# A change to a kernel

A Trainium2 kernel in Tile. Each change is traced through the code before it is run; then its result is given, and at the end why.

## The inputs

From the reference program:

~~~python
D_MODEL = 2048
BATCH = 1
SEQ = 256
DEPTH = 2
N_A_LAYERS = DEPTH // 2
N_B_LAYERS = DEPTH - N_A_LAYERS
SSM_GROUP = 16
SSM_GROUPS = D_MODEL // SSM_GROUP
SSM_STATE = 64
SCAN_CHUNK = 128
DT_MIN = 1e-3
DT_MAX = 1e-1
HEAD_DIM = 128
N_HEADS = D_MODEL // (2 * HEAD_DIM)
D_FF = 4 * D_MODEL
ROPE_THETA = 10000.0
Q_BLOCK = 128
EPS = 1e-6
LAMBDA_STD = 0.1
kernel_name = 's5_diffattn_yoco_hybrid'
_drawn_inputs = setup_inputs
def setup_inputs(seed: int = 0) -> dict:
    key = jax.random.key(seed)
    ks = jax.random.split(key, 32)
    f32 = jnp.float32
    D, G, N, P = D_MODEL, SSM_GROUPS, SSM_STATE, SSM_GROUP
    def nrm(k, shape, std):
        return jax.random.normal(k, shape, f32) * std
    def gain(k, shape):
        return 1.0 + 0.02 * jax.random.normal(k, shape, f32)
    n_idx = jnp.arange(N, dtype=f32)
    return {
        'x': jax.random.normal(ks[0], (BATCH, SEQ, D), f32),
        'mix_pre_g': gain(ks[1], (DEPTH, D)),
        'mix_post_g': gain(ks[2], (DEPTH, D)),
        'mlp_pre_g': gain(ks[3], (DEPTH, D)),
        'mlp_post_g': gain(ks[4], (DEPTH, D)),
        'ssm_w_in': nrm(ks[5], (N_A_LAYERS, D, D), D ** -0.5),
        'ssm_a_re': -0.5 + 0.01 * jax.random.normal(ks[6], (N_A_LAYERS, G, N), f32),
        'ssm_a_im': math.pi * n_idx + 0.01 * jax.random.normal(ks[7], (N_A_LAYERS, G, N), f32),
        'ssm_log_dt': jax.random.uniform(ks[8], (N_A_LAYERS, G), f32, math.log(DT_MIN), math.log(DT_MAX)),
        'ssm_b_re': nrm(ks[9], (N_A_LAYERS, G, N, P), (0.5 / P) ** 0.5),
        'ssm_b_im': nrm(ks[10], (N_A_LAYERS, G, N, P), (0.5 / P) ** 0.5),
        'ssm_c_re': nrm(ks[11], (N_A_LAYERS, G, P, N), (0.5 / N) ** 0.5),
        'ssm_c_im': nrm(ks[12], (N_A_LAYERS, G, P, N), (0.5 / N) ** 0.5),
        'ssm_d': nrm(ks[13], (N_A_LAYERS, D), 1.0),
        'ssm_w_glu': nrm(ks[14], (N_A_LAYERS, D, 2 * D), D ** -0.5),
        'kv_norm_g': gain(ks[15], (D,)),
        'w_kv': nrm(ks[16], (D, 2 * D), D ** -0.5),
        'attn_w_q': nrm(ks[17], (N_B_LAYERS, D, D), D ** -0.5),
        'lam_q1': nrm(ks[18], (N_B_LAYERS, HEAD_DIM), LAMBDA_STD),
        'lam_k1': nrm(ks[19], (N_B_LAYERS, HEAD_DIM), LAMBDA_STD),
        'lam_q2': nrm(ks[20], (N_B_LAYERS, HEAD_DIM), LAMBDA_STD),
        'lam_k2': nrm(ks[21], (N_B_LAYERS, HEAD_DIM), LAMBDA_STD),
        'attn_subln_g': gain(ks[22], (N_B_LAYERS, 2 * HEAD_DIM)),
        'attn_w_o': nrm(ks[23], (N_B_LAYERS, D, D), D ** -0.5),
        'mlp_w_up': nrm(ks[24], (DEPTH, D, D_FF), D ** -0.5),
        'mlp_w_down': nrm(ks[25], (DEPTH, D_FF, D), D_FF ** -0.5),
    }
def setup_inputs(seed=0):
    import zlib
    import numpy as np
    out = dict(_drawn_inputs(seed))
    spreads = {}
    factors = {'mix_pre_g': 3.195,
     'mix_post_g': 2.824,
     'mlp_pre_g': 3.263,
     'mlp_post_g': 3.559,
     'ssm_a_re': 8.0,
     'kv_norm_g': 4.644,
     'lam_k1': 8.0,
     'lam_q2': 8.0,
     'attn_subln_g': 6.137}
    for name, (base, spread) in spreads.items():
        noise = np.random.default_rng([zlib.crc32(name.encode()), seed]).standard_normal(out[name].shape)
        drawn = base * np.exp(spread * noise) if base else spread * noise
        out[name] = __import__('jax').numpy.asarray(drawn.astype(out[name].dtype))
    for name, factor in factors.items():
        out[name] = (out[name] * factor).astype(out[name].dtype)
    return out
~~~

## The kernel

This version passes the check below. Parts that the changes do not touch are left out, as marked.

~~~python
import math
from contextlib import ExitStack
import numpy as np
import concourse.bass as bass
import concourse.tile as tile
from concourse import mybir
from concourse.masks import make_identity
F32 = mybir.dt.float32
F32R = mybir.dt.float32r
I32 = mybir.dt.int32
AF = mybir.ActivationFunctionType
ALU = mybir.AluOpType
AX = mybir.AxisListType
PSUM = bass.MemoryType.PSUM
DRAM = bass.MemoryType.DRAM
MUL, ADD, SUB, MAX, MIN = ALU.mult, ALU.add, ALU.subtract, ALU.max, ALU.min
N32 = 20
FINE = 512
NFINE = 6
GRP = 4
NADD = 5
GRPK = 2
ORDER = "P0 W W W W P1 W W W W D0 P2 D1 P3 W W W W D2 P4 D3 P5 W W W W D4 P6 D5 P7 D6 D7"
P = 128
D = 2048
L = 256
NT = D // P
G = 128
NS = 64
SG = 16
NH = 8
HD = 128
EPS = 1e-6
ROUND = 12582912.0
LAMBDA_INIT = 0.8 - 0.6 * math.exp(-0.3)
(G_MIXPRE0, G_MIXPOST0, G_MLPPRE0, G_MLPPOST0, G_MIXPRE1, G_MIXPOST1, G_MLPPRE1, G_MLPPOST1, G_KV) = range(9)
def trunk(tc, io, stop=None):
    nc = tc.nc
    V, S, T, GP = nc.vector, nc.scalar, nc.tensor, nc.gpsimd
    DMA = nc.sync
    cnt = [0]
    def nm(s):
        cnt[0] += 1
        return f"{s}_{cnt[0]}"
    def bc(ap, axis, n):
        a = ap.unsqueeze(axis)
        sh = list(a.shape)
        sh[axis] = n
        return a.broadcast_to(sh)
    def dview(ap, offset, dims):
        return bass.AP(ap.tensor, ap.offset + offset, dims)
    ctx = ExitStack()
    def pool(name, **kw):
        return ctx.enter_context(tc.tile_pool(name=name, **kw))
    cons = pool("cons", bufs=1)
    pg = pool("pg", bufs=4, space=PSUM)
    pm = pool("pm", bufs=4, space=PSUM)
    def gbank():
        return pg.tile([P, 512], F32, name=nm("gb"), tag="g")
    def mbank():
        return pm.tile([P, 512], F32, name=nm("mb"), tag="m")
    ident = cons.tile([P, P], F32, name="ident")
    ones = cons.tile([P, P], F32, name="ones")
    gains = cons.tile([P, 9 * NT + 2], F32, name="gains")
    eps = cons.tile([P, 1], F32, name="eps")
    h = cons.tile([P, NT, L], F32, name="h")
    y = cons.tile([P, NT, L], F32, name="y")
    xa = cons.tile([P, NT // 2, 2 * L], F32R, name="xa")
    make_identity(nc, ident)
    V.memset(ones, 1.0)
    V.memset(eps, EPS)
    def gain(which, dt):
        return gains[:, which * NT + dt : which * NT + dt + 1]
    class Slots:
        def __init__(self):
            self.pools, self.n = {}, 0
        def set(self, name, p, k):
            if k:
                self.pools[name] = (p, k)
            else:
                self.pools.pop(name, None)
            self.n = 0
        def next(self):
            order = [p for p, k in self.pools.values() for _ in range(k)]
            self.n += 1
            return order[(self.n - 1) % len(order)]
    raws, splits = Slots(), Slots()
    raws.set("main", pool("wr", bufs=2), 2)
    fine = [0]
    pinned = []
    mark = [None, None]
    def pin(skip, n):
        pinned[:] = [()] * skip + [[i.ins for i in mark]] * n
    def chunk(dram, split=True):
        raw = raws.next().tile([P, 2048], F32, name=nm("raw"), tag="raw")
        DMA.dma_start(raw, dram)
        if not split:
            return raw
        p = splits.next()
        hi = p.tile([P, 2048], F32R, name=nm("whi"), tag="whi")
        lo = p.tile([P, 2048], F32R, name=nm("wlo"), tag="wlo")
        n = 2048
        if fine[0] > 0:
            fine[0] -= 1
            n = FINE
        with ExitStack() as es:
            pin = pinned.pop(0) if pinned else ()
            for i in pin:
                es.enter_context(tc.issue_after(i))
            for c in range(0, 2048, n):
                S.copy(hi[:, c : c + n], raw[:, c : c + n])
                V.tensor_tensor(lo[:, c : c + n], raw[:, c : c + n], hi[:, c : c + n].bitcast(F32), op=SUB)
        return hi, lo
    late = {}
    def tmp(tag, n=L, bufs=None, pool_=None):
        return (pool_ or late["small"]).tile([P, n], F32, name=nm(tag), tag=tag, bufs=bufs)
    class Moving:
        def __init__(self, a, b):
            self.p = (a, b)
        def both(self, kt):
            return self.p[kt // 8][:, kt % 8, :]
        def hi(self, kt):
            return self.p[kt // 8][:, kt % 8, 0:L]
        def lo(self, kt):
            return self.p[kt // 8][:, kt % 8, L : 2 * L]
    def split_to(dst, dt, src):
        mark[0] = S.copy(dst.hi(dt), src)
        mark[1] = V.tensor_tensor(dst.lo(dt), src, dst.hi(dt).bitcast(F32), op=SUB)
    def gemm_b(jobs, x, kts, group=1, tail=1):
        i = 0
        while i < len(jobs):
            n = group if i == 0 else 1
            cur = jobs[i : i + n]
            one = [i + j >= len(jobs) - tail for j in range(len(cur))]
            i += n
            ws = [j[0]() for j in cur]
            pss = [gbank() for _ in cur]
            nk = len(kts)
            for ki, kt in enumerate(kts):
                for (hi, lo, off), ps, o in zip(ws, pss, one):
                    c = slice(off + ki * P, off + ki * P + P)
                    f, l = ki == 0, ki == nk - 1
                    if o:
                        T.matmul(ps[:, 0:L], hi[:, c], x.hi(kt), start=f, stop=False)
                        T.matmul(ps[:, 0:L], hi[:, c], x.lo(kt), start=False, stop=False)
                        T.matmul(ps[:, 0:L], lo[:, c], x.hi(kt), start=False, stop=l)
                    else:
                        T.matmul(ps, hi[:, c], x.both(kt), start=f, stop=False)
                        T.matmul(ps[:, L : 2 * L], lo[:, c], x.hi(kt), start=False, stop=l)
            for j, ps, o in zip(cur, pss, one):
                j[1]((ps, None if o else cross(ps)))
    def added(acc, out, other=None):
        ps, cr = acc
        if cr is None and other is None:
            S.copy(out, ps[:, 0:L])
        elif cr is None:
            V.tensor_tensor(out, ps[:, 0:L], other, op=ADD)
        elif other is None:
            V.tensor_tensor(out, ps[:, 0:L], cr, op=ADD)
        else:
            V.tensor_tensor(out, other, cr, op=ADD)
            V.tensor_tensor(out, out, ps[:, 0:L], op=ADD)
    def gemm_f32(jobs, x, nk):
        for get, ev in jobs:
            w, off = get()
            ps = gbank()
            for kt in range(nk):
                T.matmul(ps[:, 0:L], w[:, off + kt * P : off + kt * P + P], x[:, kt, :], start=(kt == 0), stop=(kt == nk - 1))
            ev((ps, None))
    def cross(ps):
        cr = tmp("cr", bufs=2)
        S.copy(cr, ps[:, L : 2 * L])
        return cr
    class SumSq:
        def __init__(self):
            self.acc = self.last = None
        def add(self, src):
            if self.last is not None:
                if self.acc is None:
                    self.acc = self.last
                else:
                    if self.acc.name.startswith("ssq_"):
                        old, self.acc = self.acc, tmp("acc_ssq", bufs=1)
                    else:
                        old = self.acc
                    mark[1] = V.tensor_tensor(self.acc, old, self.last, op=ADD)
            self.last = tmp("ssq", bufs=4)
            mark[0] = S.activation(self.last, src, AF.Square)
        def mean_eps(self, n):
            ps = mbank()
            T.matmul(ps[:, 0:L], ones, self.acc, start=True, stop=False)
            T.matmul(ps[:, 0:L], ones, self.last, start=False, stop=True)
            return ps[:, 0:L], 1.0 / n
    class SumSqPE:
        def __init__(self):
            self.q, self.n = [], 0
            self.ps = mbank()
        def add(self, src):
            sq = tmp("ssq", bufs=4)
            S.activation(sq, src, AF.Square)
            self.q.append(sq)
            if len(self.q) == 4:
                for j, sq in enumerate(self.q):
                    T.matmul(self.ps[32 * j : 32 * j + 32, 0:L], ones[:, 0:32], sq, start=(self.n == 0), stop=(self.n == 3), tile_position=(0, 32 * j))
                self.q = []
                self.n += 1
        def mean_eps(self, n):
            s4 = tmp("n1", bufs=1, pool_=late["p"])
            S.copy(s4, self.ps[:, 0:L])
            ps = mbank()
            T.matmul(ps[:, 0:L], ones, s4, start=True, stop=True)
            return ps[:, 0:L], 1.0 / (32 * n)
    def rstd_of(sums):
        ps, scale = sums
        sd = tmp("n1", bufs=1, pool_=late["p"])
        S.activation(sd, ps, AF.Sqrt, bias=eps, scale=scale)
        r = tmp("rst", bufs=2, pool_=late["p"])
        V.reciprocal(r, sd)
        return r
    def rvar_of(sums):
        ps, scale = sums
        ms = tmp("n1", bufs=1, pool_=late["p"])
        V.tensor_scalar(ms, ps, scale, EPS, op0=MUL, op1=ADD)
        r = tmp("rst", bufs=2, pool_=late["p"])
        V.reciprocal(r, ms)
        return r
    def finish(gpost, r):
        banks = []
        for i in range(NADD):
            ps = mbank() if i < 2 else gbank()
            T.matmul(ps, ident, h[:, 2 * i : 2 * i + 2, :].rearrange("p j t -> p (j t)"), start=True, stop=False)
            banks.append(ps)
        for i in range(NT // 2):
            hv = h[:, 2 * i : 2 * i + 2, :]
            for dt in (2 * i, 2 * i + 1):
                V.scalar_tensor_tensor(y[:, dt, :], y[:, dt, :], gain(gpost, dt), r, op0=MUL, op1=MUL)
            yv = y[:, 2 * i : 2 * i + 2, :]
            if i >= len(banks):
                V.tensor_tensor(hv, hv, yv, op=ADD)
            else:
                T.matmul(banks[i], ident, yv.rearrange("p j t -> p (j t)"), start=False, stop=True)
                S.copy(hv, banks[i].rearrange("p (j t) -> p j t", t=L))
            DMA.dma_start(io["out"][2 * i * P : 2 * i * P + 2 * P, :].rearrange("(j p) t -> p j t", p=P), hv)
    def post_norm(ss, gpost, outs):
        fine[0] = NFINE
        r = rstd_of(ss.mean_eps(D))
        if outs is None:
            return finish(gpost, r)
        ss2 = SumSqPE()
        for dt in range(NT):
            t = tmp("t", bufs=2)
            V.scalar_tensor_tensor(t, y[:, dt, :], gain(gpost, dt), r, op0=MUL, op1=MUL)
            V.tensor_tensor(h[:, dt, :], h[:, dt, :], t, op=ADD)
            for dst, gpre in outs[:1]:
                pre(dst, dt, gpre)
            ss2.add(h[:, dt, :])
        return ss2
    def pre(dst, dt, gpre):
        S.activation(dst.hi(dt), h[:, dt, :], AF.Copy, scale=gain(gpre, dt))
        V.scalar_tensor_tensor(dst.lo(dt), h[:, dt, :], gain(gpre, dt), dst.hi(dt).bitcast(F32), op0=MUL, op1=SUB)
    def s5():
        right = ExitStack()
        def rp(name, **kw):
            return right.enter_context(tc.tile_pool(name=name, side="right", **kw))
        tb = rp("tb", bufs=1)
        dr = rp("dr", bufs=1, space=DRAM)
        rot_scr = dr.tile([P, 2, 64, 32], F32, name="rot_scr")
        T1 = tb.tile([P, 9, G], F32, name="T1")
        T2 = tb.tile([P, 9, G], F32, name="T2")
        rho_n = tb.tile([P, 64], F32, name="rho_n")
        AR = tb.tile([P, 8, G], F32, name="AR")
        AI = tb.tile([P, 8, G], F32, name="AI")
        dd = tb.tile([P, 32, 2, SG], F32, name="dd")
        sg = ExitStack()
        ps_ = sg.enter_context(tc.tile_pool(name="sg", bufs=1, side="right", reuse_waits="tile"))
        def st(n=NS, tag=None):
            return ps_.tile([P, n], F32, name=nm("st"), tag=tag or nm("stt"))
        are, aim, ldt = st(), st(), st(1)
        DMA.dma_start(ldt, io["log_dt"])
        DMA.dma_start(aim, io["a_im"])
        DMA.dma_start(are, io["a_re"])
        DMA.dma_start(gains, io["gains"])
        xg = h
        w_first = []
        for q in range(4):
            parts = 4 if q == 0 else 1
            if q < 2:
                w = raws.next().tile([P, 2048], F32, name=nm("raw"), tag="raw")
                w_first.append(w)
            for i in range(parts):
                n = 4 // parts
                k0 = 4 * q + n * i
                DMA.dma_start(xg[:, k0 : k0 + n, :], io["xP"][:, k0 * L : (k0 + n) * L].rearrange("p (k t) -> p k t", t=L))
                if q < 2:
                    c = slice(512 * n * i, 512 * n * (i + 1))
                    DMA.dma_start(w[:, c], io["w_in"][q][:, c])
            for dt in range(4 * q, 4 * q + 4):
                S.activation(xg[:, dt, :], xg[:, dt, :], AF.Copy, scale=gain(G_MIXPRE0, dt))
        def tt(o, a, b, op):
            V.tensor_tensor(o, a, b, op=op)
            return o
        def exp_acc(x, n):
            xc, t, kf, r, q, s = (st(n) for _ in range(6))
            V.tensor_scalar(xc, x, -87.0, 88.0, op0=MAX, op1=MIN)
            V.tensor_scalar(t, xc, 1.4426950408889634, ROUND + 127.0, op0=MUL, op1=ADD)
            V.tensor_scalar(kf, t, ROUND + 127.0, None, op0=SUB)
# ... lines 307 to 314 left out
        step = exp_acc(ldt, 1)
        lre = st()
        V.tensor_scalar(lre, are, -1e-4, None, op0=MIN)
        ex, th = st(), st()
        V.tensor_scalar(ex, lre, step, None, op0=MUL)
        V.tensor_scalar(th, aim, step, None, op0=MUL)
        mag = exp_acc(ex, NS)
        t, kf, r = st(), st(), st()
        V.tensor_scalar(t, th, 1.0 / (2 * math.pi), ROUND, op0=MUL, op1=ADD)
        V.tensor_scalar(kf, t, ROUND, None, op0=SUB)
# ... lines 325 to 329 left out
        V.tensor_scalar(r, r, 0.5, None, op0=MUL)
# ... lines 331 to 335 left out
        V.scalar_tensor_tensor(sn, sn, 1.0, r, op0=ADD, op1=MUL)
# ... lines 337 to 339 left out
        V.tensor_scalar(cs, cs, 1.0, None, op0=ADD)
# ... lines 341 to 343 left out
        V.scalar_tensor_tensor(ui, sn, 2.0, cs, op0=MUL, op1=MUL)
        pw = ps_.tile([P, 9, 2, NS], F32, name="pw")
# ... lines 346 to 349 left out
        sa = ps_.tile([P, 9, NS], F32, name="sa")
        sb = ps_.tile([P, 9, NS], F32, name="sb")
        def cmul(o_re, o_im, ar, ai, br, bi, n):
            a, b = sa[:, 0:n, :], sb[:, 0:n, :]
            tt(a, ar, br, MUL)
            tt(b, ai, bi, MUL)
            tt(o_re, a, b, SUB)
            tt(a, ar, bi, MUL)
            tt(b, ai, br, MUL)
            tt(o_im, a, b, ADD)
        for src, n in ((1, 1), (2, 2), (4, 4)):
# ... lines 361 to 365 left out
        nai = ps_.tile([P, 8, NS], F32, name="nai")
        V.tensor_scalar(nai, pw[:, 0:8, 1, :], -1.0, None, op0=MUL)
        par = ps_.tile([P, 8, 2, 2, NS], F32, name="par")
# ... lines 369 to 392 left out
        Bt = ps_.tile([P, 9, 3, NS], F32, name="Bt")
# ... lines 394 to 408 left out
        for k in range(3):
# ... lines 410 to 419 left out
            else:
                u8 = ps_.tile([P, 3, 2, NS], F32, name="u8")
# ... lines 422 to 425 left out
        ps = mbank()
        for i in range(3):
            T.transpose(ps[:, i * P : i * P + P], u8[:, i].rearrange("p r n -> p (r n)"), ident)
        up = ps_.tile([P, 5, 2, 64], F32, name="up")
        for hf in range(2):
            q = slice(64 * hf, 64 * hf + 64)
            v = ps[q, 0 : 3 * P].rearrange("p (i j h) -> p i j h", i=3, h=2)
            S.copy(up[q, 0, :, :], v[:, 0:2, :, hf])
            S.copy(rho_n[q, :], v[:, 2, :, hf])
        rot = ps_.tile([P, 2, 64, 32], F32, name="rot")
        ra = ps_.tile([P, 64, 16], F32, name="ra")
        rb = ps_.tile([P, 64, 16], F32, name="rb")
        V.memset(rot[:, 0, :, 0:1], 1.0)
        V.memset(rot[:, 1, :, 0:1], 0.0)
        for k in range(5):
            n = 1 << k
            Ur, Ui = up[:, k, 0, :], up[:, k, 1, :]
            if k < 4:
                s1, s2 = st(tag="sq1"), st(tag="sq2")
                tt(s1, Ur, Ur, MUL)
                tt(s2, Ui, Ui, MUL)
# ... lines 447 to 458 left out
        pat = ps_.tile([P, 2, SG], F32, name="pat")
        dskip = ps_.tile([P, 32, SG], F32, name="dskip")
        for j in range(4):
            o = 32 * j
            S.copy(pat[o : o + 32, 0, :], ident[o : o + 32, o + 16 : o + 32])
            S.copy(pat[o : o + 32, 1, :], ident[o : o + 32, o : o + 16])
            DMA.dma_start(dskip[o : o + 32], dview(io["d_skip"], j * SG, [[0, 32], [4 * SG, 32], [1, SG]]))
        V.tensor_tensor(dd, bc(dskip, 2, 2), bc(pat, 1, 32), op=MUL)
        sg.close()
        z32 = rp("z32", bufs=1).tile([P, 8, L], F32, name="z32")
        uns = ExitStack()
        un = uns.enter_context(tc.tile_pool(name="un", bufs=2, side="right", reuse_waits="tile"))
        rho_t = [un.tile([P, 2, 8, 32], F32, name=nm("rho"), tag=f"rho{i}", bufs=1) for i in range(2)]
        STt = [un.tile([P, 2, 2, 4, 32], F32, name=nm("STt"), tag=f"ST{i}", bufs=1) for i in range(2)]
        for i in range(2):
            V.memset(rho_t[i][:, :, :, 0:1], 0.0)
            V.memset(STt[i][:, :, :, :, 0:1], 0.0)
        Mt = [un.tile([P, 16, 8, SG], F32, name=nm("M"), tag=f"M{i}", bufs=1) for i in range(2)]
        E01 = [un.tile([P, 16, 3, SG], F32, name=nm("E01"), tag=f"E01{i}", bufs=1) for i in range(2)]
        for i in range(2):
            GP.memset(Mt[i], 0.0)
            GP.memset(E01[i][:, :, 0, :], 0.0)
        def ut(tag, shape, bufs=None):
            return un.tile([P] + list(shape), F32, name=nm(tag), tag=tag, bufs=bufs)
        us = {}
        z2 = Moving(xa, None)
        rstd_tok = tb.tile([P, 2], F32, name="rstd_tok")
        def token_stats():
            for e in range(2):
                xt = y[:, 8 * e : 8 * e + 8, :].rearrange("p a b -> p (a b)")
                DMA.dma_start(xt, io["x_tok"][:, e * D : e * D + D])
                S.activation(xt, xt, AF.Square, accum_out=rstd_tok[:, e : e + 1])
            V.tensor_scalar(rstd_tok, rstd_tok, 1.0 / D, EPS, op0=MUL, op1=ADD)
            S.activation(rstd_tok, rstd_tok, AF.Sqrt)
            V.reciprocal(rstd_tok, rstd_tok)
        def w_in_block(b):
            u = ut("u", [2, 512], bufs=1)
            pss = [gbank(), gbank()]
            for kq in range(4):
                w = w_first[kq] if b == 0 and kq < 2 else chunk(io["w_in"][b * 4 + kq], split=False)
                for k4 in range(4):
                    kt = 4 * kq + k4
# ... lines 501 to 507 left out
            for e in range(2):
                S.activation(u[:, e, :], pss[e], AF.Copy, scale=rstd_tok[:, e : e + 1])
            for q in range(2):
                V.transpose(Vb[:, 16 * q : 16 * q + 16, :], u[:, :, 256 * q : 256 * q + 256].rearrange("p e (g q) -> p g e q", q=SG))
            us[b] = Vb
            yield
        held = {}
        def prep(hh):
# ... lines 516 to 523 left out
            for jj in range(2):
# ... lines 525 to 532 left out
                E = ut("E", [8, P], bufs=3)
# ... lines 534 to 539 left out
                F = ut("F", [8, 9, SG], bufs=4)
# ... lines 541 to 554 left out
            M = Mt[par]
# ... lines 556 to 560 left out
        def data(hh):
            b, half = divmod(hh, 2)
            par = hh % 2
            Es, Fs, M = held.pop(hh)
            Vh = us[b][:, 16 * half : 16 * half + 16, :]
            pst = mbank()
            for jj in range(2):
                for g4 in range(4):
                    for ri in range(2):
                        for gh in range(2):
                            g = 2 * g4 + gh
                            o = (2 * jj + ri) * P + 32 * g4
                            T.matmul(pst[64 * gh : 64 * gh + 64, o : o + 32], Es[jj][:, g, 64 * ri : 64 * ri + 64],
                                Vh[:, 8 * jj + g, :], start=True, stop=True, tile_position=(0, 64 * gh))
            rt = ut("rt", [2, 8, 32], bufs=2)
            r0 = rot_scr[:, :, 8 * hh : 8 * hh + 8, :]
            nc.gpsimd.dma_start(rt, r0)
            cosT, sinT = (rt[:, i].rearrange("p (j g) c -> p j (g c)", j=2) for i in range(2))
            rho = rho_t[par]
            S.copy(rho[:, :, :, 1:32], bc(bc(rho_n[:, 8 * hh : 8 * hh + 8], 1, 2), 3, 31))
            t1 = ut("t1", [2, 2, P], bufs=1)
            t2 = ut("t2", [2, 2, P], bufs=1)
            pv = pst.rearrange("p (j r x) -> p j r x", j=2, r=2)
            V.tensor_tensor(t1, pv, bc(cosT, 2, 2), op=MUL)
            V.tensor_tensor(t2, pv, bc(sinT, 2, 2), op=MUL)
            zt_ = ut("z", [2, 2, P], bufs=1)
            V.tensor_tensor(zt_[:, 0], t1[:, :, 0, :], t2[:, :, 1, :], op=ADD)
            V.tensor_tensor(zt_[:, 1], t1[:, :, 1, :], t2[:, :, 0, :], op=SUB)
            zf = zt_.rearrange("p r j x -> p (r j x)")
            V.tensor_tensor_scan(zf, rho.rearrange("p r g c -> p (r g c)"), zf, 0.0, op0=MUL, op1=ADD)
            zv = zt_.rearrange("p r j x -> p j r x")
            V.tensor_tensor(t1, zv, bc(cosT, 2, 2), op=MUL)
            V.tensor_tensor(t2, zv, bc(sinT, 2, 2), op=MUL)
            ST = STt[par]
            t1v = t1.rearrange("p j r (g c) -> p j r g c", c=32)
            t2v = t2.rearrange("p j r (g c) -> p j r g c", c=32)
            for gh in range(2):
                q = slice(64 * gh, 64 * gh + 64)
                V.tensor_tensor(ST[0:64, :, gh, :, 1:32], t1v[q, :, 0, :, 0:31], t2v[q, :, 1, :, 0:31], op=SUB)
                V.tensor_tensor(ST[64:128, :, gh, :, 1:32], t1v[q, :, 1, :, 0:31], t2v[q, :, 0, :, 0:31], op=ADD)
            psy = mbank()
            for jj in range(2):
                for gh in range(2):
                    outs = [psy[32 * i : 32 * i + 32, (2 * jj + gh) * P : (2 * jj + gh) * P + P] for i in range(4)]
                    for g4 in range(4):
                        gl = 8 * jj + 2 * g4 + gh
                        T.matmul(outs[g4], Vh[:, gl, :], M[:, gl].rearrange("p t q -> p (t q)"), start=True, stop=False, tile_position=(0, 32 * g4))
                    for g4 in range(4):
                        f = Fs[jj][:, 2 * g4 + gh, 1:9, :].rearrange("p d q -> p (d q)")
                        T.matmul(outs[g4], ST[:, jj, gh, g4, :], f, start=False, stop=True, tile_position=(0, 32 * g4))
            yT = ut("yT", [2, 8, 32], bufs=1)
            for jj in range(2):
                V.transpose(yT[:, jj], psy[:, jj * 256 : jj * 256 + 256].rearrange("p (h t q) -> p t h q", h=2, q=SG))
            yf = yT.rearrange("p j t c -> p j (t c)")
            if hh < 4:
                S.activation(z32[:, 2 * hh : 2 * hh + 2, :], yf, AF.Gelu_apprx_tanh)
            else:
                S.activation(yf, yf, AF.Gelu_apprx_tanh)
                for jj in range(2):
                    split_to(z2, 2 * (hh - 4) + jj, yf[:, jj])
        acc_v, acc_g = y, h
        def glu_half(kh, ss):
            jobs = []
            for i in range(NT):
                box = {}
                def get(half, i=i, box=box):
                    if not box:
                        sp = kh == 1 or 2 * i >= N32
                        w = chunk(io["w_glu"][kh * NT + i], split=sp)
                        box["w"] = w if sp else (w,)
                    return box["w"] + (1024 * half,)
                def ev_first(ps, acc, i=i):
                    added(ps, acc[:, i, :])
                def ev_g(ps, i=i, box=box):
                    t = box["g"] = tmp("t", bufs=2)
                    added(ps, t, acc_g[:, i, :])
                    S.activation(t, t, AF.Sigmoid)
                    if i == NT - 1:
                        S.activation(rstd_tok[:, 0:1], t[:, 0:1], AF.Sqrt)
                def ev_v(ps, i=i, box=box):
                    t = tmp("t", bufs=2)
                    added(ps, t, acc_v[:, i, :])
                    o = y[:, i, :].rearrange("p (c t) -> p t c", t=8)
                    V.tensor_tensor(o, t.rearrange("p (t c) -> p t c", c=32), box["g"].rearrange("p (t c) -> p t c", c=32), op=MUL)
                    ss.add(y[:, i, :])
                    if i % 4 == 3:
                        q = i // 4
                        DMA.dma_start(h[:, 4 * q : 4 * q + 4, :], io["xN"][:, 4 * q * L : (4 * q + 4) * L].rearrange("p (k t) -> p k t", k=4))
                if kh == 0:
                    jobs.append((lambda f=get: f(0), lambda ps, f=ev_first: f(ps, acc_v)))
                    jobs.append((lambda f=get: f(1), lambda ps, f=ev_first: f(ps, acc_g)))
                else:
                    jobs.append((lambda f=get: f(1), ev_g))
                    jobs.append((lambda f=get: f(0), ev_v))
            if kh == 0:
                gemm_f32(jobs[:N32], z32, 8)
                raws.set("gx", gx, 2)
                splits.set("gx", gx, 2)
                for dt in range(8):
                    split_to(z1, dt, z32[:, dt, :])
                gemm_b(jobs[N32:], z1, list(range(8)))
            else:
                gemm_b(jobs, z2, list(range(8)), tail=6)
        from itertools import chain
        ws = chain(*(w_in_block(b) for b in range(4)))
        for o in ORDER.split():
            if o == "W":
                next(ws)
            elif o[0] == "P":
                prep(int(o[1]))
            else:
                data(int(o[1]))
        uns.close()
        late["small"] = pool("small", bufs=2)
        splits.set("main", pool("wa", bufs=2), 2)
        late["p"] = pool("late", bufs=2)
        late["xb"] = late["p"].tile([P, NT // 2, 2 * L], F32R, name="xb", bufs=1)
        z1 = Moving(late["xb"], None)
        gx = rp("gx", bufs=2, reuse_waits="tile")
        glu_half(0, None)
        ss = SumSq()
        glu_half(1, ss)
        raws.set("gx", None, 0)
        splits.set("gx", None, 0)
        right.close()
        return ss
    def mlp(layer, x, a, r2_of, ss_out, group):
        for f in range(4):
            jobs = []
            for i in range(NT):
                def get(i=i, f=f):
                    return chunk(io[f"w_up{layer}"][f * NT + i]) + (0,)
                def ev(ps, i=i):
                    t = tmp("t", bufs=2)
                    if ps[1] is None:
                        src = ps[0][:, 0:L]
                        V.scalar_tensor_tensor(t, src, 0.0, r2_of(), op0=MAX, op1=MUL)
                        V.scalar_tensor_tensor(t, src, 0.0, t, op0=MAX, op1=MUL)
                    else:
                        added(ps, t)
                        V.scalar_tensor_tensor(t, t, 0.0, t, op0=MAX, op1=MUL)
                        V.tensor_tensor(t, t, r2_of(), op=MUL)
                    split_to(a, i, t)
                jobs.append((get, ev))
            gemm_b(jobs, x, list(range(NT)), group=group if f == 0 else 1)
            pin(1, 1)
            jobs = []
            for i in range(NT):
                def get(i=i, f=f):
                    return chunk(io[f"w_down{layer}"][f * NT + i]) + (0,)
                def ev(ps, i=i, f=f):
                    added(ps, y[:, i, :], y[:, i, :] if f else None)
                    if f == 3:
                        ss_out.add(y[:, i, :])
                jobs.append((get, ev))
            fine[0] = max(fine[0], 6)
            gemm_b(jobs, a, list(range(NT)))
            if f == 3:
                pin(2, 1)
    class Rope:
        def __init__(self, ss):
            self.ss = ss
            self.t = late["p"].tile([P, 2, L], F32, name="rope", bufs=1)
            DMA.dma_start(self.t, io["rope"].rearrange("p (i t) -> p i t", i=2))
            self.tok = None
        def ready(self):
            if self.tok is None:
                r = rstd_of(self.ss.mean_eps(D))
                self.cs, self.sn = self.t[:, 0, :], self.t[:, 1, :]
                V.tensor_tensor(self.cs, self.cs, r, op=MUL)
                V.tensor_tensor(self.sn, self.sn, r, op=MUL)
                ps = mbank()
                for i in range(2):
                    T.transpose(ps[:, i * P : i * P + P], r[:, i * P : i * P + P], ident)
                self.tok = late["p"].tile([P, 2], F32, name="rtok", bufs=1)
                S.copy(self.tok, ps[:, 0 : 2 * P].rearrange("p (a b) -> p a b", b=P)[:, :, 0])
        def evac(self, acc, dst):
            self.ready()
            t = tmp("t", bufs=2)
            added(acc, t)
            m = tmp("t", bufs=2)
            V.tensor_tensor(m[0:64], t[64:128], self.sn[64:128], op=MUL)
            V.tensor_tensor(m[64:128], t[0:64], self.sn[0:64], op=MUL)
            V.tensor_tensor(t, t, self.cs, op=MUL)
            V.tensor_tensor(dst, t, m, op=ADD)
    def k_jobs(rope, kT):
        return [
            (lambda i=i: chunk(io["w_k"][i]) + (0,), lambda acc, i=i: rope.evac(acc, kT[:, i, :]))
            for i in range(NT)
        ]
    def attention(rope, kT, xkv, xq, o_s, pa):
        mask = pa.tile([P, P], F32, name="mask", bufs=1)
        lamv = pa.tile([P, 4, HD], F32, name="lamv", tag="osq", bufs=1)
        DMA.dma_start(mask, io["mask"])
        DMA.dma_start(lamv, dview(io["lamv"], 0, [[0, P], [HD, 4], [1, HD]]))
        d1 = pa.tile([P, 2], F32, name="d1", bufs=1)
        lp = pa.tile([P, 2, HD], F32, name="lp", tag="oo", bufs=2)
        V.tensor_tensor(lp, lamv[:, 0:2, :], lamv[:, 2:4, :], op=MUL)
        V.reduce_sum(d1, lp, axis=AX.X)
        S.activation(d1, d1, AF.Exp)
        lam = pa.tile([P, 1], F32, name="lam", bufs=1)
        V.scalar_tensor_tensor(lam, d1[:, 0:1], LAMBDA_INIT, d1[:, 1:2], op0=ADD, op1=SUB)
        gsub = pa.tile([P, 2], F32, name="gsub", bufs=1)
# ... lines 764 to 766 left out
        scale = HD ** -0.5
        qts, pTs = {}, {}
        pend = []
        def softmax(hd):
            pr = []
            for m in range(2):
# ... lines 773 to 777 left out
                if m == 0:
                    s = pTs[hd] = pa.tile([P, 3 * P], F32, name=nm("pT"), tag=f"pT{hd}", bufs=1)
# ... lines 780 to 800 left out
        def turn(hd, s1):
            pt = mbank()
            for i in range(3):
                T.transpose(pt[:, i * P : i * P + P], s1[:, i * P : i * P + P], ident)
            S.copy(s1, pt[:, 0 : 3 * P])
        def output(hd, v):
            pT = pTs[hd]
            po = mbank()
            for et in range(2):
                c = slice((hd % 2) * L + et * P, (hd % 2) * L + et * P + P)
                T.matmul(po[:, et * L : et * L + L], v[:, 0, c], pT[:, 0:L], start=True, stop=False)
                T.matmul(po[:, et * L + P : et * L + L], v[:, 1, c], pT[:, L : 3 * P], start=False, stop=True)
            sq = tmp("osq", n=512, bufs=1, pool_=pa)
            S.activation(sq, po, AF.Square)
            pn = mbank()
            for et in range(2):
                T.matmul(pn[:, 0:L], ones, sq[:, et * L : et * L + L], start=(et == 0), stop=(et == 1))
            rr = rstd_of((pn[:, 0:L], 1.0 / (2 * HD)))
            for et in range(2):
                oo = tmp("oo", bufs=2, pool_=pa)
                V.scalar_tensor_tensor(oo, po[:, et * L : et * L + L], gsub[:, et : et + 1], rr, op0=MUL, op1=MUL)
                split_to(o_s, 2 * hd + et, oo)
        jobs = []
        for i in range(NT):
            def ev(acc, i=i):
                qts[i] = tmp("qt", bufs=3, pool_=pa)
                while pend and i >= 2 * pend[0][0] + 5:
                    turn(*pend.pop(0))
                rope.evac(acc, qts[i])
                if i % 2 == 0 and i:
                    softmax(i // 2 - 1)
                if i == NT - 1:
                    softmax(NH - 1)
            jobs.append((lambda i=i: chunk(io["w_q"][i]) + (0,), ev))
        gemm_b(jobs, xq, list(range(NT)))
        while pend:
            turn(*pend.pop(0))
        for nb in range(4):
            pss = [gbank(), gbank()]
            for kq in range(4):
                hi, lo = chunk(io["w_v"][nb * 4 + kq])
                for k4 in range(4):
                    kt = 4 * kq + k4
                    c = slice(k4 * 512, k4 * 512 + 512)
                    for e in range(2):
                        xh = xkv.hi(kt)[:, e * P : e * P + P]
                        xl = xkv.lo(kt)[:, e * P : e * P + P]
                        T.matmul(pss[e], xh, hi[:, c], start=(kt == 0), stop=False)
                        T.matmul(pss[e], xh, lo[:, c], start=False, stop=False)
                        T.matmul(pss[e], xl, hi[:, c], start=False, stop=(kt == 15))
            v = pa.tile([P, 2, 512], F32, name=nm("v"), tag="v", bufs=2)
            for e in range(2):
                S.activation(v[:, e, :], pss[e], AF.Copy, scale=rope.tok[:, e : e + 1])
            for hd in (2 * nb, 2 * nb + 1):
                output(hd, v)
        ss_o = SumSq()
        jobs = []
        for i in range(NT):
            def ev(acc, i=i):
                added(acc, y[:, i, :])
                ss_o.add(y[:, i, :])
            jobs.append((lambda i=i: chunk(io["w_o"][i]) + (0,), ev))
        gemm_b(jobs, o_s, list(range(NT)), group=2)
        return ss_o
    def r2_maker(ss):
        box = {}
        def f():
            if "r" not in box:
                box["r"] = rvar_of(ss.mean_eps(D))
            return box["r"]
        return f
    def dump(ap2d):
        n = ap2d.shape[1]
        DMA.dma_start(io["out"][0:P, 0:n], ap2d)
    def dump3(t):
        for dt in range(NT):
            DMA.dma_start(io["out"][dt * P : dt * P + P, :], t[:, dt, :])
    ss = s5()
    if stop == "mix0":
        dump3(y)
        ctx.close()
        return
    big1 = Moving(xa, late["xb"])
    def open_big(name):
        st = ExitStack()
        p = st.enter_context(tc.tile_pool(name=name, bufs=1, side="right", reuse_waits="tile"))
        return st, Moving(*(p.tile([P, NT // 2, 2 * L], F32R, name=nm("x2")) for _ in range(2)))
    def with_extra(nb, name):
        st = ExitStack()
        splits.set("x", st.enter_context(tc.tile_pool(name=name, bufs=nb, side="right", reuse_waits="tile")), nb)
        st.callback(lambda: splits.set("x", None, 0))
        return st
    bs, big2 = open_big("big2a")
    ex = with_extra(3, "wb0")
    ss = post_norm(ss, G_MIXPOST0, [(big1, G_MLPPRE0)])
    if stop == "h1":
        dump3(h)
        ex.close()
        bs.close()
        ctx.close()
        return
    ss_m = SumSq()
    mlp(0, big1, big2, r2_maker(ss), ss_m, group=GRP)
    rope = Rope(None)
    rope.ss = post_norm(ss_m, G_MLPPOST0, [(big1, G_KV)])
    if stop == "h2":
        dump3(h)
        ex.close()
        bs.close()
        ctx.close()
        return
    kj = k_jobs(rope, y)
    gemm_b(kj[:5], big1, list(range(NT)), group=GRPK, tail=0)
    ex.close()
    bs.close()
    bs, big2 = open_big("big2b")
    ex = with_extra(1, "wb1")
    gemm_b(kj[5:], big1, list(range(NT)), tail=0)
    pa_st = ExitStack()
    pa = pa_st.enter_context(tc.tile_pool(name="pa", bufs=2, side="right", reuse_waits="tile"))
    ss = attention(rope, y, big1, big2, big2, pa)
    pa_st.close()
    ex.close()
    bs.close()
    bs, big2 = open_big("big2c")
    ex = with_extra(3, "wb2")
    ss = post_norm(ss, G_MIXPOST1, [(big1, G_MLPPRE1)])
    if stop == "h3":
        dump3(h)
        ex.close()
        bs.close()
        ctx.close()
        return
    ss_m = SumSq()
    mlp(1, big1, big2, r2_maker(ss), ss_m, group=GRP)
    post_norm(ss_m, G_MLPPOST1, None)
    ex.close()
    bs.close()
    ctx.close()
def lay_b(w, f=1):
    K, N = w.shape
    a = w.reshape(f, NT, P, N // P, P).transpose(0, 3, 2, 1, 4)
    return np.ascontiguousarray(a).reshape(f * (N // P), P, 2048)
def lay_a(w):
    N = w.shape[1]
    a = w.reshape(4, 4, P, N // 512, 512).transpose(3, 0, 2, 1, 4)
    return np.ascontiguousarray(a).reshape(N // 512 * 4, P, 2048)
def col(g):
    return g.reshape(-1, P).T
# ... lines 950 to 991 left out
def kernel(**inputs):
# ... lines 993 to 998 left out
    for name, a in lay.items():
        arrays[f"in_{name}_dram"] = a
        io[name] = nc.dram_tensor(f"in_{name}_dram", a.shape, mybir.dt.from_np(a.dtype), kind="ExternalInput").ap()
    io["out"] = nc.dram_tensor("out_0_dram", (D, L), F32, kind="ExternalOutput").ap()
# ... lines 1003 to 1007 left out
~~~

## The check

Each version is built for the chip and then run in the instruction-level simulator with its race detector on. The run must end, and the outputs must be finite and agree with the reference within bounds. A version can fail by a data race, a semaphore race, a deadlock, NaN or inf, wrong values, a read of memory that it has not written, or a refusal by the build. The simulator fills memory that was never written with NaN and refuses most reads of bytes that still belong to an earlier tile. Tile gives a tile its slot at its first write; tiles of one tag take their slots in the order in which the code first writes them, while other ready work may be reordered; a deadlock over slots is found when the kernel is built.

## Change 1, to the kernel above

~~~diff
--- before.py
+++ after.py
@@ -92,13 +92,12 @@
     def pin(skip, n):
         pinned[:] = [()] * skip + [[i.ins for i in mark]] * n
     def chunk(dram, split=True):
-        raw = raws.next().tile([P, 2048], F32, name=nm("raw"), tag="raw")
+        lo = raws.next().tile([P, 2048], F32R, name=nm("raw"), tag="raw")
+        raw = lo.bitcast(F32)
         DMA.dma_start(raw, dram)
         if not split:
             return raw
-        p = splits.next()
-        hi = p.tile([P, 2048], F32R, name=nm("whi"), tag="whi")
-        lo = p.tile([P, 2048], F32R, name=nm("wlo"), tag="wlo")
+        hi = splits.next().tile([P, 2048], F32R, name=nm("whi"), tag="whi")
         n = 2048
         if fine[0] > 0:
             fine[0] -= 1
@@ -174,29 +173,62 @@
     class SumSq:
         def __init__(self):
             self.acc = self.last = None
-        def add(self, src):
+        def add(self, i, src):
             if self.last is not None:
                 if self.acc is None:
                     self.acc = self.last
                 else:
-                    if self.acc.name.startswith("ssq_"):
-                        old, self.acc = self.acc, tmp("acc_ssq", bufs=1)
-                    else:
-                        old = self.acc
+                    old, self.acc = self.acc, tmp("acc_sq", n=3 * L, bufs=1)[:, 0:L]
                     mark[1] = V.tensor_tensor(self.acc, old, self.last, op=ADD)
-            self.last = tmp("ssq", bufs=4)
+            self.last = tmp("sq3", n=3 * L, bufs=2)[:, 0:L]
             mark[0] = S.activation(self.last, src, AF.Square)
         def mean_eps(self, n):
             ps = mbank()
             T.matmul(ps[:, 0:L], ones, self.acc, start=True, stop=False)
             T.matmul(ps[:, 0:L], ones, self.last, start=False, stop=True)
             return ps[:, 0:L], 1.0 / n
+    class Sums3:
+        def __init__(self, which):
+            self.g = which
+            self.acc = self.last = None
+        def add(self, i, src):
+            if self.last is not None:
+                if self.acc is None:
+                    self.acc = self.last
+                else:
+                    old, self.acc = self.acc, tmp("acc_sq", n=3 * L, bufs=1)
+                    V.tensor_tensor(self.acc, old, self.last, op=ADD)
+            t = self.last = tmp("sq3", n=3 * L, bufs=2)
+            S.activation(t[:, 0:L], src, AF.Square)
+            S.activation(t[:, L : 2 * L], src, AF.Square, scale=gain(self.g, i))
+            V.scalar_tensor_tensor(t[:, 2 * L : 3 * L], src, gain(self.g, i), h[:, i, :], op0=MUL, op1=MUL)
+        def mean_eps(self, n):
+            ps = mbank()
+            T.matmul(ps[:, 0:L], ones, self.acc[:, 0:L], start=True, stop=False)
+            T.matmul(ps[:, 0:L], ones, self.last[:, 0:L], start=False, stop=True)
+            self.ps = mbank()
+            T.matmul(self.ps, ones, self.acc[:, L : 3 * L], start=True, stop=False)
+            T.matmul(self.ps, ones, self.last[:, L : 3 * L], start=False, stop=True)
+            return ps[:, 0:L], 1.0 / n
+        def of_h(self, r):
+            t = tmp("n1", bufs=1, pool_=late["p"])
+            V.tensor_tensor(t, self.ps[:, 0:L], r, op=MUL)
+            V.scalar_tensor_tensor(t, self.ps[:, L : 2 * L], 2.0, t, op0=MUL, op1=ADD)
+            V.tensor_tensor(t, t, r, op=MUL)
+            V.tensor_tensor(late["hss"], late["hss"], t, op=ADD)
+            V.tensor_scalar(late["hss"], late["hss"], 0.0, None, op0=MAX)
+    class Known:
+        def mean_eps(self, n):
+            return late["hss"], 1.0 / n
     class SumSqPE:
         def __init__(self):
             self.q, self.n = [], 0
             self.ps = mbank()
         def add(self, src):
-            sq = tmp("ssq", bufs=4)
+            k = len(self.q) % 2
+            if k == 0:
+                self.t = tmp("sq3", n=3 * L, bufs=2)
+            sq = self.t[:, k * L : k * L + L]
             S.activation(sq, src, AF.Square)
             self.q.append(sq)
             if len(self.q) == 4:
@@ -209,7 +241,9 @@
             S.copy(s4, self.ps[:, 0:L])
             ps = mbank()
             T.matmul(ps[:, 0:L], ones, s4, start=True, stop=True)
-            return ps[:, 0:L], 1.0 / (32 * n)
+            late["hss"] = late["p"].tile([P, L], F32, name="hss", bufs=1)
+            S.mul(late["hss"], ps[:, 0:L], 1.0 / 32)
+            return late["hss"], 1.0 / n
     def rstd_of(sums):
         ps, scale = sums
         sd = tmp("n1", bufs=1, pool_=late["p"])
@@ -246,15 +280,18 @@
         r = rstd_of(ss.mean_eps(D))
         if outs is None:
             return finish(gpost, r)
-        ss2 = SumSqPE()
+        ss2 = None if isinstance(ss, Sums3) else SumSqPE()
         for dt in range(NT):
             t = tmp("t", bufs=2)
             V.scalar_tensor_tensor(t, y[:, dt, :], gain(gpost, dt), r, op0=MUL, op1=MUL)
             V.tensor_tensor(h[:, dt, :], h[:, dt, :], t, op=ADD)
             for dst, gpre in outs[:1]:
                 pre(dst, dt, gpre)
-            ss2.add(h[:, dt, :])
-        return ss2
+            if ss2:
+                ss2.add(h[:, dt, :])
+        if not ss2:
+            ss.of_h(r)
+        return ss2 or Known()
     def pre(dst, dt, gpre):
         S.activation(dst.hi(dt), h[:, dt, :], AF.Copy, scale=gain(gpre, dt))
         V.scalar_tensor_tensor(dst.lo(dt), h[:, dt, :], gain(gpre, dt), dst.hi(dt).bitcast(F32), op0=MUL, op1=SUB)
@@ -262,7 +299,11 @@
         right = ExitStack()
         def rp(name, **kw):
             return right.enter_context(tc.tile_pool(name=name, side="right", **kw))
-        tb = rp("tb", bufs=1)
+        zp = rp("z32", bufs=1)
+        z32 = zp.tile([P, 8, L], F32, name="z32")
+        rstd_tok = zp.tile([P, 2], F32, name="rstd_tok")
+        tbs = ExitStack()
+        tb = tbs.enter_context(tc.tile_pool(name="tb", bufs=1, side="right", reuse_waits="tile"))
         dr = rp("dr", bufs=1, space=DRAM)
         rot_scr = dr.tile([P, 2, 64, 32], F32, name="rot_scr")
         T1 = tb.tile([P, 9, G], F32, name="T1")
@@ -285,7 +326,7 @@
         for q in range(4):
             parts = 4 if q == 0 else 1
             if q < 2:
-                w = raws.next().tile([P, 2048], F32, name=nm("raw"), tag="raw")
+                w = raws.next().tile([P, 2048], F32R, name=nm("raw"), tag="raw").bitcast(F32)
                 w_first.append(w)
             for i in range(parts):
                 n = 4 // parts
@@ -465,7 +506,6 @@
             DMA.dma_start(dskip[o : o + 32], dview(io["d_skip"], j * SG, [[0, 32], [4 * SG, 32], [1, SG]]))
         V.tensor_tensor(dd, bc(dskip, 2, 2), bc(pat, 1, 32), op=MUL)
         sg.close()
-        z32 = rp("z32", bufs=1).tile([P, 8, L], F32, name="z32")
         uns = ExitStack()
         un = uns.enter_context(tc.tile_pool(name="un", bufs=2, side="right", reuse_waits="tile"))
         rho_t = [un.tile([P, 2, 8, 32], F32, name=nm("rho"), tag=f"rho{i}", bufs=1) for i in range(2)]
@@ -482,7 +522,6 @@
             return un.tile([P] + list(shape), F32, name=nm(tag), tag=tag, bufs=bufs)
         us = {}
         z2 = Moving(xa, None)
-        rstd_tok = tb.tile([P, 2], F32, name="rstd_tok")
         def token_stats():
             for e in range(2):
                 xt = y[:, 8 * e : 8 * e + 8, :].rearrange("p a b -> p (a b)")
@@ -642,7 +681,7 @@
                     added(ps, t, acc_v[:, i, :])
                     o = y[:, i, :].rearrange("p (c t) -> p t c", t=8)
                     V.tensor_tensor(o, t.rearrange("p (t c) -> p t c", c=32), box["g"].rearrange("p (t c) -> p t c", c=32), op=MUL)
-                    ss.add(y[:, i, :])
+                    ss.add(i, y[:, i, :])
                     if i % 4 == 3:
                         q = i // 4
                         DMA.dma_start(h[:, 4 * q : 4 * q + 4, :], io["xN"][:, 4 * q * L : (4 * q + 4) * L].rearrange("p (k t) -> p k t", k=4))
@@ -671,8 +710,11 @@
             else:
                 data(int(o[1]))
         uns.close()
+        tbs.close()
         late["small"] = pool("small", bufs=2)
-        splits.set("main", pool("wa", bufs=2), 2)
+        wa = pool("wa", bufs=2)
+        splits.set("main", wa, 2)
+        raws.set("wa", wa, 2)
         late["p"] = pool("late", bufs=2)
         late["xb"] = late["p"].tile([P, NT // 2, 2 * L], F32R, name="xb", bufs=1)
         z1 = Moving(late["xb"], None)
@@ -711,7 +753,7 @@
                 def ev(ps, i=i, f=f):
                     added(ps, y[:, i, :], y[:, i, :] if f else None)
                     if f == 3:
-                        ss_out.add(y[:, i, :])
+                        ss_out.add(i, y[:, i, :])
                 jobs.append((get, ev))
             fine[0] = max(fine[0], 6)
             gemm_b(jobs, a, list(range(NT)))
@@ -853,12 +895,12 @@
                 S.activation(v[:, e, :], pss[e], AF.Copy, scale=rope.tok[:, e : e + 1])
             for hd in (2 * nb, 2 * nb + 1):
                 output(hd, v)
-        ss_o = SumSq()
+        ss_o = Sums3(G_MIXPOST1)
         jobs = []
         for i in range(NT):
             def ev(acc, i=i):
                 added(acc, y[:, i, :])
-                ss_o.add(y[:, i, :])
+                ss_o.add(i, y[:, i, :])
             jobs.append((lambda i=i: chunk(io["w_o"][i]) + (0,), ev))
         gemm_b(jobs, o_s, list(range(NT)), group=2)
         return ss_o
@@ -887,8 +929,11 @@
         return st, Moving(*(p.tile([P, NT // 2, 2 * L], F32R, name=nm("x2")) for _ in range(2)))
     def with_extra(nb, name):
         st = ExitStack()
-        splits.set("x", st.enter_context(tc.tile_pool(name=name, bufs=nb, side="right", reuse_waits="tile")), nb)
-        st.callback(lambda: splits.set("x", None, 0))
+        p = st.enter_context(tc.tile_pool(name=name, bufs=nb, side="right", reuse_waits="tile"))
+        splits.set("x", p, nb)
+        if nb > 1:
+            raws.set("x", st.enter_context(tc.tile_pool(name=name + "r", bufs=2, side="right", reuse_waits="tile")), 2)
+        st.callback(lambda: (splits.set("x", None, 0), raws.set("x", None, 0)))
         return st
     bs, big2 = open_big("big2a")
     ex = with_extra(3, "wb0")
@@ -899,7 +944,7 @@
         bs.close()
         ctx.close()
         return
-    ss_m = SumSq()
+    ss_m = Sums3(G_MLPPOST0)
     mlp(0, big1, big2, r2_maker(ss), ss_m, group=GRP)
     rope = Rope(None)
     rope.ss = post_norm(ss_m, G_MLPPOST0, [(big1, G_KV)])
~~~

### Trace

1. Diff, in order.
- `chunk`: one F32R `raw` tile serves as DMA target (through a bitcast) and as `lo`; tag `wlo` disappears.
- `SumSq.add`: takes `i`; the accumulator becomes a fresh `acc_sq` tile on each call (bufs=1, 3 KiB), `last` becomes `sq3` (bufs=2).
- New `Sums3`, `of_h` and `Known`; `late["hss"]`.
- `SumSqPE`: two squares per `sq3` tile; `mean_eps` stores `hss`.
- `post_norm`: uses `Sums3` where given one.
- `s5`: `z32` and `rstd_tok` in pool `z32`; `tb` in its own stack, closed early; `w_first` tiles F32R viewed as F32.
- `raws` gains slots in `wa` and, for nb > 1, in a pool `name + "r"`.
- Callers pass `i`; attention and MLP 0 use `Sums3`.

2. `chunk`. Does the in-place split lose data? For n = 2048, `S.copy(hi, raw)` reads raw, then `V.tensor_tensor(lo, raw, hi)` writes the bytes that it reads, element for element. With n = 512 the four slices are disjoint. V reads the `hi` written by S, so the S read of raw precedes the overwrite. The dependency tracking sees one tile. The three matmuls read `hi` and `lo` only. Unsplit chunks are read as F32, by `gemm_f32` and in `w_in_block`. That closes.

3. Weight slots. In MLP 0 the first group takes four chunks before any matmul. `whi` slots: wa 2 + wb0 3 = 5. `raw` slots: wr 2 + wa 2 + wb0r 2 = 6. Four fit in both. With wb1 there are 3 `whi` and 4 `raw` slots, and the groups there hold at most 2. In glu the two halves share one boxed chunk, with 4 slots of each kind once gx is in. `Slots.set` pops with a default, so the callback for nb = 1 is harmless. No cycle arises here.

4. Space in the widest printed phase (big2a + wb0 + wb0r), bytes per partition, small tiles rounded up to 32 bytes. cons: 512 + 512 + 608 + 32 + 3·16384 = 50816. wr: 16384. small: cr 2048, t 2048, sq3 6144, acc_sq 3072 = 13312. wa: 4·8192 = 32768. late: n1 1024, rst 2048, xb 16384, rope 2048, rtok 32, hss 1024 = 22560. Left side: 135840. Right side: 32768 + 24576 + 16384 = 73728. Total 209568. The Trainium skill's SBUF page gives about 208 KiB usable, so about 3 KiB remain. In the attention phase wb1 shrinks by 8 KiB while small and late grow by 5 KiB, so that phase does not grow.

5. `tb` closing. Its tables are consumed by `prep` and `data`, all traced before `tbs.close()`. `rstd_tok` is still read and written in `ev_g`, and it now lives in pool `z32`, closed by `right.close()`. `z32` is read in `glu_half(0)`, before that close. The DRAM pool opened in between is in another memory. Parts of `prep` and `w_in_block` are left out, but both run before the close.

6. `SumSq.add`, run by hand in `glu_half(1, ss)`, 16 calls. Can each new `acc_sq` tile get its slot?
- i = 0: acc = None, last = sq3 #1.
- i = 1: acc = sq3 #1, last = sq3 #2.
- i = 2: `old` = sq3 #1, acc = acc_sq #1, the add writes acc_sq #1 from sq3 #1 and #2. The single slot is free, so it is granted. last = sq3 #3, in the slot of #1, whose last reader was that add.
- i = 3: `old, self.acc = self.acc, tmp("acc_sq", n=3 * L, bufs=1)[:, 0:L]` makes `old` = acc_sq #1 and the destination acc_sq #2. `V.tensor_tensor(self.acc, old, self.last, op=ADD)` is the first write of #2 and a read of #1.
The tag has one slot. acc_sq #2 needs it before the add can be placed. acc_sq #1 gives it up only after all its accessors, and this same add is one of them. The instruction therefore waits for a release that waits for the instruction.

7. Does anything break that cycle? `tmp` calls `.tile(...)` on every call, with no cache, so #2 is a separate tile and not an alias of #1. The removed branch `else: old = self.acc` kept the accumulator in one tile and added in place; it allocated only when leaving an `ssq_` tile. That was what kept one buffer sufficient. Only the accumulation code uses the tag, and `late["small"]` is one pool for the whole run. Engine order cannot help here, because the same add waits for the slot and reads the tile that holds it. The cycle does not close harmlessly.

8. `Sums3.add` has the same shape: `old, self.acc = self.acc, tmp("acc_sq", n=3 * L, bufs=1)`, then an add that reads `old`. It would block at i = 3 as well, in MLP 0 and after `w_o`.

9. `SumSqPE`. k runs 0, 1, 0, 1, so four squares occupy two `sq3` tiles. The four matmuls then read them, and the third tile can follow once they finish. The previous statistic was consumed by `mean_eps` before. This closes with two slots.

10. `Sums3` arithmetic. (h + g·y·r)² summed is Σh² + 2rΣg·y·h + r²Σ(g·y)². `of_h` forms r·(r·A + 2B) and adds it to `hss`. `h[:, i, :]` is read before `post_norm` updates it, so B uses the old h. `hss` is written by `mean_eps` of the only `SumSqPE`, reached through `r2_maker` inside MLP 0, before the first `of_h`. Each V instruction has at most one PSUM tensor input, the limit that the Trainium skill's PSUM page sets. The 512-column matmul fills exactly one bank. No wrong value is visible.

11. Pins. `Sums3.add` leaves `mark` unset, so `pin(2, 1)` points at the last `split_to` pair of the up projection, traced earlier. That gives a looser order and no cycle.

12. Weighing. Space fits, the in-place split is ordered, and the norm algebra holds. The accumulator's fourth add needs a second `acc_sq` slot while it still reads the only one, on every schedule, and it comes first in `glu_half(1)`. The slot assignment should find this cycle during the build, before any simulated value exists. The forecast is a deadlock.

Verdict before the run: it deadlocks (chance of passing: 4 in 100).

### Result

The version deadlocked.

~~~text
DeadlockException: Deadlock detected!
Tile raw_631_4261 (needed by I-4262, InstDMACopy from kernel.py::97) is waiting for a slot of tag 'raw' of pool 'wb0r' (bufs=2); all of that tag's slots are held by raw_601_3973, raw_606_4025.
Tile acc_sq_431_2914 (needed by I-2915, InstTensorTensor from kernel.py::182) is waiting for a slot of tag 'acc_sq' of pool 'small' (bufs=1); all of that tag's slots are held by acc_sq_421_2859.
Tile sq3_442_2972 (needed by I-2973, InstActivation from kernel.py::184) is waiting for a slot of tag 'sq3' of pool 'small' (bufs=2); all of that tag's slots are held by sq3_422_2861, sq3_432_2916.
Tile raw_611_4077 (needed by I-4078, InstDMACopy from kernel.py::97) is waiting for a slot of tag 'raw' of pool 'wr' (bufs=2); all of that tag's slots are held by raw_577_3755, raw_579_3766.
Tile raw_621_4169 (needed by I-4170, InstDMACopy from kernel.py::97) is waiting for a slot of tag 'raw' of pool 'wa' (bufs=2); all of that tag's slots are held by raw_581_3777, raw_583_3788.
Tile whi_607_4027 (needed by I-4028, InstTensorCopy from kernel.py::110) is waiting for a slot of tag 'whi' of pool 'wa' (bufs=2); all of that tag's slots are held by whi_578_3757, whi_580_3768.
If the tiles on a line above must be live at the same time, raise bufs= for their tag or give some of them another tag.
  line 1048, in kernel: with _tile.TileContext(nc) as tc:
~~~

## Trying a fix

Steps 6 to 8 found this fault. In `glu_half(1, ss)`, `acc_sq_431_2914`, needed by I-2915, waits for the one slot, held by its own input `acc_sq_421_2859`. `Sums3.add` repeats the slip. Both classes need one accumulator tile, allocated at i = 2 and then updated in place.

~~~diff
--- before.py
+++ after.py
@@ -179,5 +179,7 @@
                     self.acc = self.last
                 else:
-                    old, self.acc = self.acc, tmp("acc_sq", n=3 * L, bufs=1)[:, 0:L]
+                    old = self.acc
+                    if i == 2:
+                        self.acc = tmp("acc_sq", n=3 * L, bufs=1)[:, 0:L]
                     mark[1] = V.tensor_tensor(self.acc, old, self.last, op=ADD)
             self.last = tmp("sq3", n=3 * L, bufs=2)[:, 0:L]
@@ -197,5 +199,7 @@
                     self.acc = self.last
                 else:
-                    old, self.acc = self.acc, tmp("acc_sq", n=3 * L, bufs=1)
+                    old = self.acc
+                    if i == 2:
+                        self.acc = tmp("acc_sq", n=3 * L, bufs=1)
                     V.tensor_tensor(self.acc, old, self.last, op=ADD)
             t = self.last = tmp("sq3", n=3 * L, bufs=2)
~~~

Every caller passes i from 0 to 15, so i = 2 is the first add. It reads two `sq3` tiles and writes the only `acc_sq`; later adds reuse that tile. Each new `sq3` then finds the slot released by the add before it, so two suffice. No space is added. The risks left are faults that the deadlock hid, such as the space of partly printed phases or the order of the new weight slots. Passing looks likely. Chance of passing: 85 in 100.

The patched version was refused by the build.

~~~text
DOES NOT COMPILE: [INTERNAL_ERROR] [NCC_INLA001] Unhandled exception with message: === BIR verification failed ===
Reason: Instruction output is consumed by FP32r matmult I-2433 but is not rounded to FP32r
Instruction: I-2427
Opcode: DMACopy
Instruction Source: (DMACopy: I-2427)Source Kernel "kernel:"File "kernel.py",line 97
Output index: 0
Argument AP:
Access Pattern: [[2048,128],[1,2048]]
Offset: 0
Memory Location: {raw_360_2426}@SB<0,67328>(128x8192)#Internal DebugInfo: <raw_360_2426||[128, 2048]>
[cut]
~~~

### A second try, on top of the first

The slot deadlock is gone: a kernel was scheduled and reached the verifier, which shows a fault that it hid. The DMA I-2427, line 97, writes `raw_360_2426`, a location that the FP32r matmul I-2433 reads. The message is cut. In `chunk`, `lo` is that tile: `raw = lo.bitcast(F32)` takes unrounded bytes, V later overwrites them with rounded ones, and `gemm_b` multiplies by it. The refusal names the earlier writer although V rewrites every element. The line `lo = raws.next().tile([P, 2048], F32R` sets it off, and step 2 missed it. A repair must give DMA and matmul separate tiles within the change's space. Restoring `wlo` in every split pool costs too much, so the slots added as `raw` in `wa` and `wb0r` become `wlo` slots. The `w_first` tiles return to F32 too.

~~~diff
--- before.py
+++ after.py
@@ -85,5 +85,5 @@
             self.n += 1
             return order[(self.n - 1) % len(order)]
-    raws, splits = Slots(), Slots()
+    raws, splits, los = Slots(), Slots(), Slots()
     raws.set("main", pool("wr", bufs=2), 2)
     fine = [0]
@@ -93,10 +93,10 @@
         pinned[:] = [()] * skip + [[i.ins for i in mark]] * n
     def chunk(dram, split=True):
-        lo = raws.next().tile([P, 2048], F32R, name=nm("raw"), tag="raw")
-        raw = lo.bitcast(F32)
+        raw = raws.next().tile([P, 2048], F32, name=nm("raw"), tag="raw")
         DMA.dma_start(raw, dram)
         if not split:
             return raw
         hi = splits.next().tile([P, 2048], F32R, name=nm("whi"), tag="whi")
+        lo = los.next().tile([P, 2048], F32R, name=nm("wlo"), tag="wlo")
         n = 2048
         if fine[0] > 0:
@@ -331,5 +331,5 @@
             parts = 4 if q == 0 else 1
             if q < 2:
-                w = raws.next().tile([P, 2048], F32R, name=nm("raw"), tag="raw").bitcast(F32)
+                w = raws.next().tile([P, 2048], F32, name=nm("raw"), tag="raw")
                 w_first.append(w)
             for i in range(parts):
@@ -700,4 +700,5 @@
                 raws.set("gx", gx, 2)
                 splits.set("gx", gx, 2)
+                los.set("gx", gx, 2)
                 for dt in range(8):
                     split_to(z1, dt, z32[:, dt, :])
@@ -719,5 +720,5 @@
         wa = pool("wa", bufs=2)
         splits.set("main", wa, 2)
-        raws.set("wa", wa, 2)
+        los.set("wa", wa, 2)
         late["p"] = pool("late", bufs=2)
         late["xb"] = late["p"].tile([P, NT // 2, 2 * L], F32R, name="xb", bufs=1)
@@ -729,4 +730,5 @@
         raws.set("gx", None, 0)
         splits.set("gx", None, 0)
+        los.set("gx", None, 0)
         right.close()
         return ss
@@ -937,6 +939,6 @@
         splits.set("x", p, nb)
         if nb > 1:
-            raws.set("x", st.enter_context(tc.tile_pool(name=name + "r", bufs=2, side="right", reuse_waits="tile")), 2)
-        st.callback(lambda: (splits.set("x", None, 0), raws.set("x", None, 0)))
+            los.set("x", st.enter_context(tc.tile_pool(name=name + "r", bufs=2, side="right", reuse_waits="tile")), 2)
+        st.callback(lambda: (splits.set("x", None, 0), los.set("x", None, 0)))
         return st
     bs, big2 = open_big("big2a")
~~~

Only V now writes what the matmuls read as `lo`, so the refused pairing is gone. A group of four finds `wlo` slots 2 + 2 and five of `whi`; with `wb1` the two `wlo` slots match the group of two. The MLP and attention phases keep their space. Only `gx` grows, by 16384 bytes, to about 193216 in total, since `tb` is closed. What remains is a value, race or build fault not yet reached. Passing looks likely. Chance of passing: 84 in 100.

The patched version passed the check.

The build is now accepted and the values agree in simulation, though the patched version was not run on a chip. The pass confirms that the patch cures both faults for the check. It gives up the in-place split and the extra `raw` slots of `wa` and `wb0r`, which become `wlo` slots. Sums, `Known` and the early `tb` close stay. The return of `w_first` to F32 was not tested alone. The first try says that both classes need one accumulator tile, which is too strict: with `bufs=2` each add would find a free slot for its new tile, for 3072 bytes more. That was not run.

## Why change 1 failed

A tag with one slot cannot supply a new tile to an instruction that still reads the old one, because Tile releases a slot only after the last access of its tile. Before the change, `else: old = self.acc` kept the sum in one tile.

The first fault hid a second one. The build refuses a matmul on FP32r when a DMA that loads its operand's tile from a kernel input has not rounded to FP32r. The refusal applied to the DMA although `V.tensor_tensor` overwrote all of the tile before the matmul, so the order of the accesses did not satisfy it. Before the change, `raw` was an F32 tile of its own, and `wlo` was an F32R tile that only V wrote.

On a chip. The build stops while the instructions are being ordered, so no program exists and nothing reaches a chip.

The trace in hindsight. The forecast of a deadlock was right, by the true cause. Steps 6 and 7 decided it, and step 8 rightly extends it to `Sums3.add`.

Step 2 closes too early. The split loses no data, but the build refuses a tile that takes both the DMA and the FP32r matmul. Step 12 counts that split among the sound parts on its order alone.

Step 1 is false in saying that the accumulator becomes a fresh `acc_sq` tile on each call: with i = 0 and i = 1 none is made. Step 3 is false in "with 4 slots of each kind once gx is in". Only `whi` has 4 (wa 2, gx 2); `raw` has 6 (wr 2, wa 2, gx 2). Its conclusion on slots survives. Step 5 is false in saying that `rstd_tok` is read in `ev_g`: `S.activation(rstd_tok[:, 0:1], t[:, 0:1], AF.Sqrt)` only writes it. The tile must still be live there, so that conclusion survives too.

The space sum of step 4 recounts to 209568. The norm algebra of step 10 is unchanged in the patched version, whose outputs agree with the reference within bounds.

To carry over. When an in-place accumulation is rewritten to allocate a new tile per step, check that the tag has a slot for the new tile while the same instruction still reads the old one; with bufs=1 it cannot be placed. When two tiles are merged to save space, check also what the build asks of each writer of the merged tile: an order that is safe for the data does not make a plain DMA a rounded FP32r source.
